# A change to a kernel

A Trainium2 kernel in Tile. Each change is traced through the code before it is run; then its result is given, and at the end why.

## The inputs

From the reference program:

~~~python
D_MODEL = 1024
BATCH = 1
SEQ = 512
DEPTH = 2
GRID_W = 64
CTX_LEN = 256
N_MIXERS = 2
N_LAYERS_A = (DEPTH + N_MIXERS - 1) // N_MIXERS
N_LAYERS_B = DEPTH // N_MIXERS
N_MOD = 6
NORM_EPS = 1e-6
CHUNK = 128
GMLP_WIDTH = 2 * D_MODEL
GMLP_GROUP_CH = 128
GMLP_GROUPS = GMLP_WIDTH // GMLP_GROUP_CH
LN_EPS = 1e-5
RWKV_HEAD = 64
RWKV_HEADS = D_MODEL // RWKV_HEAD
DECAY_LORA = 64
AAA_LORA = 64
GATE_LORA = 160
GN_EPS = 64e-5
N_DIR = 2
N_GROUPS = 4
EXPERTS_PER_GROUP = 8
N_EXPERTS = N_GROUPS * EXPERTS_PER_GROUP
EXPERT_HIDDEN = 512
TOP_K = 2
MOE_BLOCK = 128
HEAD_DIM = 64
BLOCK = 128
A_HEADS = 8
A_KV_HEADS = 2
A_WINDOW = 128
B_HEADS = 8
B_CONFIGS = ((128, 1), (512, 4), (2048, 16))
NUM_BUCKETS = 32
MAX_DISTANCE = 2048
C_HEADS = 16
C_Q_RANK = 256
C_KV_RANK = 128
C_NOPE = 64
C_ROPE = 32
C_V = 64
ROPE_THETA = 10000.0
EPS = 1e-6
A_WIDTH = A_HEADS * HEAD_DIM
A_KV_WIDTH = A_KV_HEADS * HEAD_DIM
B_WIDTH = B_HEADS * HEAD_DIM
AB_WIDTH = A_WIDTH + B_WIDTH
def setup_inputs(seed=0):
    out = dict(first_inputs(seed))
    for name, value in second_inputs(seed + 1).items():
        if name != "x":
            out[name + "_2"] = value
    return out
def setup_inputs(seed=0):
    import zlib
    import numpy as np
    out = dict(_drawn_inputs(seed))
    spreads = {}
    factors = {'ga_b_in': 4.689,
     'ga_ln_g': 3.171,
     'ga_ln_b': 8.0,
     'ga_b_out': 4.057,
     'rw_w1': 6.46,
     'rw_w2': 7.443,
     'rw_a1': 2.755,
     'rw_k_k': 2.849,
     'rw_ln_g': 2.81,
     'rw_ln_b': 8.0,
     'moe_b_grp': 4.407,
     'moe_b_exp': 7.235,
     'norm_w_2': 8.0,
     'ab_sinks_2': 8.0,
     'c_q_norm_2': 8.0,
     'c_kv_norm_2': 8.0,
     'final_norm_2': 2.817}
    for name, (base, spread) in spreads.items():
        noise = np.random.default_rng([zlib.crc32(name.encode()), seed]).standard_normal(out[name].shape)
        drawn = base * np.exp(spread * noise) if base else spread * noise
        out[name] = jnp.asarray(drawn.astype(out[name].dtype))
    for name, factor in factors.items():
        out[name] = (out[name] * factor).astype(out[name].dtype)
    return out
~~~

## The kernel

This version passes the check below. Parts that the changes do not touch are left out, as marked.

~~~python
import math
from contextlib import ExitStack
import numpy as np
import concourse.bass as bass
import concourse.tile as tile
from concourse import mybir
from concourse.masks import make_identity
F32 = mybir.dt.float32
F32R = mybir.dt.float32r
BF = mybir.dt.bfloat16
I32 = mybir.dt.int32
U32 = mybir.dt.uint32
# ... lines 13 to 18 left out
KD = D // P
# ... lines 20 to 32 left out
    K = Ctx()
    nc = tc.nc
    K.tc, K.nc, K.A, K.out, K.es = tc, nc, A, out, es
    c = es.enter_context(tc.tile_pool(name="const", bufs=1))
    K.const = c
    K.ident = c.tile([P, P], F32, name="ident")
    make_identity(nc, K.ident)
    K.nhalf = c.tile([P, 8], F32, name="nhalf")
    nc.vector.memset(K.nhalf, -0.5)
    K.dram = es.enter_context(tc.tile_pool(name="dram", bufs=1, space=DRAM))
    K.nw = 0
    K.was = ExitStack()
# ... lines 45 to 47 left out
def open_wa(K, name, n=4, raw=3, side="left"):
    K.wn = n, raw
    K.wa = K.was.enter_context(K.tc.tile_pool(name=name, bufs=1, side=side))
def half(K, src, h, n=2048, tag="wh"):
# ... lines 52 to 54 left out
def split(nc, x, hi, lo):
    nc.scalar.copy(hi, x)
# ... lines 57 to 59 left out
    def __init__(self, K, src, n=4096, pool=None):
# ... lines 61 to 81 left out
    K.x = pool.tile([P, nt, D], F32, name="xall")
# ... lines 83 to 94 left out
        self.K, self.l, self.p = K, l, p
# ... lines 96 to 108 left out
        K, l, s = self.K, self.l, self.s
# ... lines 110 to 150 left out
def bc_row(K, pool, src, n, tag, bufs=None, name=None):
# ... lines 152 to 154 left out
def mod_row(K, pool, rows, z, vec, tag, bufs=None):
    r = rows[z:z + 1, vec, :]
    return bc_row(K, pool, bass.AP(tensor=r.tensor, offset=r.offset, ap=[[0, P], [1, D]]), D, tag, bufs)
def mod_rows(K, pool, rows, vec, tag, bufs=None):
    r = rows[0:1, vec, :]
    return bc_row(K, pool, bass.AP(tensor=r.tensor, offset=r.offset, ap=[[0, P], [4 * D, 2], [1, D]]), 2 * D, tag, bufs)
def rms_T(K, pool, pp, x, t, rs, dst, tt, scale_shift, ntok=P):
# ... lines 162 to 186 left out
def rms_T2(K, pool, pp, x, rs, dst, tt, scale_shift, xn=None):
# ... lines 188 to 205 left out
def gmlp(K, ada, step, xpool):
    nc, tc, A = K.nc, K.tc, K.A
    col, rows = ada.col, ada.rows
    with tc.tile_pool(name="gm", bufs=1) as s, tc.tile_pool(name="gmt", bufs=2) as s2, \
            tc.tile_pool(name="gmp", bufs=4, space=PSUM) as p, tc.tile_pool(name="gmq", bufs=3, space=PSUM) as q:
# ... lines 211 to 215 left out
        with tc.tile_pool(name="gmh", bufs=1) as sh, ExitStack() as eu:
# ... lines 217 to 219 left out
            with tc.tile_pool(name="gmx", bufs=2) as sx:
# ... lines 221 to 283 left out
        with tc.tile_pool(name="gmo", bufs=2) as so:
            r1 = rows[0:1, GT1, :]
            for nb in range(2):
# ... lines 287 to 291 left out
                for t in range(NT):
                    vh = so.tile([P, 2, 2048], F32R, name="vh")
                    nc.scalar.copy(vh[:, 0, :], v[:, t, :])
# ... lines 295 to 302 left out
def modulated(K, xpool):
    with K.tc.tile_pool(name="ada", bufs=1) as s, K.tc.tile_pool(name="adap", bufs=1, space=PSUM) as p:
# ... lines 305 to 315 left out
def moe(K, l, nt, rows):
# ... lines 317 to 322 left out
    with tc.tile_pool(name="mo", bufs=1, side="right") as s:
# ... lines 324 to 332 left out
        with tc.tile_pool(name="mox", bufs=2) as s2, tc.tile_pool(name="mow", bufs=1) as wb, \
                tc.tile_pool(name="mop", bufs=2, space=PSUM) as p:
# ... lines 335 to 363 left out
        with tc.tile_pool(name="moc", bufs=3, side="right") as s2:
# ... lines 365 to 378 left out
def overflow(K, s, l, nt, hrow, ybuf, ov):
# ... lines 380 to 386 left out
    with tc.If(some > 0):
        with tc.tile_pool(name="ovt", bufs=2) as s2, tc.tile_pool(name="ovp", bufs=1, space=PSUM) as p:
# ... lines 389 to 394 left out
        with tc.For_i(0, NE, 1) as e:
            with tc.tile_pool(name="ovn", bufs=1) as s1:
# ... lines 397 to 399 left out
                with tc.For_i(0, n, 1) as j:
                    with tc.tile_pool(name="ovx", bufs=1) as s2, tc.tile_pool(name="ovq", bufs=2, space=PSUM) as p:
# ... lines 402 to 427 left out
            R = r2.tile([P, P], F16, name="R")
# ... lines 429 to 433 left out
def split_psum(nc, pool, ps, dst):
    nc.scalar.copy(dst[0], ps)
# ... lines 436 to 465 left out
def expert_out(K, s2, p, hT, w):
    nc = K.nc
    yo = s2.tile([P, D], F32, name="yo")
    for h in range(2):
# ... lines 470 to 472 left out
        (nc.vector.tensor_copy if h else nc.scalar.copy)(yo[:, h * 512:(h + 1) * 512], pd)
# ... lines 474 to 479 left out
def route(K, s, l, nt, rows, hrow, idx, wgt):
# ... lines 481 to 484 left out
    with tc.tile_pool(name="ro", bufs=1) as r1, tc.tile_pool(name="rt", bufs=2) as r2, \
            tc.tile_pool(name="rp", bufs=2, space=PSUM) as p:
# ... lines 487 to 509 left out
        for t in range(nt + 1):
# ... lines 511 to 519 left out
            if t > 0:
                u = t - 1
                h2T = r2.tile([P, KD, P], F32, name="h2T")
                for h in range(2):
# ... lines 524 to 526 left out
                        nc.tensor.transpose(pt[:, j, :], h2[u][:, k * P:(k + 1) * P], K.ident)
                    (nc.vector.tensor_copy if h else nc.scalar.copy)(h2T[:, 4 * h:4 * h + 4, :], pt)
                pl = p.tile([P, 36], F32, name="pl")
                for k in range(KD):
                    nc.tensor.matmul(pl, lhsT=h2T[:, k, :], rhs=wr[:, k, :], start=(k == 0), stop=(k == KD - 1))
                nc.vector.tensor_tensor(out=lg[:, u, :], in0=pl, in1=br, op=OP.add)
        nc.vector.tensor_copy(gl[:, :, 0:4], lg[:, :, 0:4])
        gm = r1.tile([P, nt, 8], F32, name="gm")
        gi = r1.tile([P, nt, 8], U32, name="gi")
        grp = r1.tile([P, nt, 1], F32, name="grp")
        for t in range(nt):
            nc.vector.max(gm[:, t, :], gl[:, t, :])
            nc.vector.max_index(gi[:, t, :], gm[:, t, :], gl[:, t, :])
        nc.vector.tensor_copy(grp, gi[:, :, 0:1])
        eg = r1.tile([P, nt, 4], F32, name="eg")
        nc.vector.tensor_tensor(out=eg, in0=lg[:, :, 0:4], in1=gm[:, :, 0:1].to_broadcast([P, nt, 4]), op=OP.subtract)
        nc.scalar.activation(eg, eg, AF.Exp)
        pg = r1.tile([P, nt, 1], F32, name="pgrp")
        nc.vector.tensor_reduce(out=pg, in_=eg, axis=mybir.AxisListType.X, op=OP.add)
        oh = r1.tile([P, nt, 4], F32, name="oh")
        nc.vector.tensor_tensor(out=oh, in0=i32_[:, None, 0:4].to_broadcast([P, nt, 4]),
                                in1=grp.to_broadcast([P, nt, 4]), op=OP.is_equal)
        el = r1.tile([P, nt, 4, EPG], F32, name="el")
        for t in range(nt):
            nc.vector.tensor_tensor(out=el[:, t], in0=lg[:, t, 4:36].rearrange("p (g j) -> p g j", j=EPG),
                                    in1=oh[:, t, :, None].to_broadcast([P, 4, EPG]), op=OP.mult)
        es = r1.tile([P, nt, EPG], F32, name="es")
        nc.vector.tensor_reduce(out=es, in_=el.rearrange("p t g j -> p t j g"), axis=mybir.AxisListType.X, op=OP.add)
        em = r1.tile([P, nt, 8], F32, name="em")
        ei = r1.tile([P, nt, 8], U32, name="ei")
        for t in range(nt):
            nc.vector.max(em[:, t, :], es[:, t, :])
            nc.vector.max_index(ei[:, t, :], em[:, t, :], es[:, t, :])
        d10 = r1.tile([P, nt, 1], F32, name="d10")
        nc.vector.tensor_tensor(out=d10, in0=em[:, :, 1:2], in1=em[:, :, 0:1], op=OP.subtract)
        nc.scalar.activation(d10, d10, AF.Exp)
        den = r1.tile([P, nt, 1], F32, name="den")
        nc.vector.scalar_tensor_tensor(den, d10, 1.0, pg, op0=OP.add, op1=OP.mult)
        nc.vector.reciprocal(wgt[:, :, 0:1], den)
        nc.vector.tensor_tensor(out=wgt[:, :, 1:2], in0=wgt[:, :, 0:1], in1=d10, op=OP.mult)
        ek = r1.tile([P, nt, 2], F32, name="ek")
        nc.vector.tensor_copy(ek, ei[:, :, 0:2])
        nc.vector.scalar_tensor_tensor(ek, grp.to_broadcast([P, nt, 2]), float(EPG), ek, op0=OP.mult, op1=OP.add)
        E = r1.tile([P, 2, nt, NE], F32, name="E")
        for k in range(2):
            nc.vector.tensor_tensor(out=E[:, k], in0=i32_[:, None, :].to_broadcast([P, nt, NE]),
                                    in1=ek[:, :, k:k + 1].to_broadcast([P, nt, NE]), op=OP.is_equal)
        Es = r1.tile([P, nt, NE], F16, name="Es")
        nc.vector.tensor_tensor(out=Es, in0=E[:, 0], in1=E[:, 1], op=OP.add)
        pr = p.tile([P, NT, NE], F32, name="pr", bufs=1)
        for t in range(nt):
            for u in range(t):
                nc.tensor.matmul(pr[:, t, :], lhsT=ones, rhs=Es[:, u, :], start=(u == 0), stop=False)
            nc.tensor.matmul(pr[:, t, :], lhsT=tri, rhs=Es[:, t, :], start=(t == 0), stop=True)
        rk = s.tile([P, 2, nt, 1], F32, name="rk")
        for k in range(2):
            tmp = r2.tile([P, nt, NE], F32, name="rtmp")
            nc.vector.tensor_tensor(out=tmp, in0=E[:, k], in1=pr[:, :nt, :], op=OP.mult)
            nc.vector.tensor_reduce(out=rk[:, k], in_=tmp, axis=mybir.AxisListType.X, op=OP.add)
        EC = s.tile([P, 2, nt, 2, NE], F16, name="EC")
        extra = s.tile([1, NE + 1], I32, name="extra")
        for k in range(2):
            for c in range(2):
                nc.vector.tensor_tensor(out=EC[:, k, :, c, :], in0=E[:, k],
                                        in1=tokid[:, c * k, :, None].to_broadcast([P, nt, NE]), op=OP.mult)
        slots(K, r2, p, nt, rk, EC, i128, idx.rearrange("p (c e) -> p c e", c=2))
        pc = p.tile([1, NE], F32, name="pc", bufs=1)
        for t in range(nt):
            nc.tensor.matmul(pc, lhsT=ones[:, 0:1], rhs=Es[:, t, :], start=(t == 0), stop=(t == nt - 1))
        cn = r1.tile([1, NE], F32, name="cn")
        nc.vector.tensor_copy(cn, pc)
        ex = r1.tile([1, NE + 1], F32, name="ex")
        nc.vector.tensor_scalar(ex[:, :NE], cn, float(P), None, op0=OP.is_gt)
        for j in range(2, nt):
            nc.vector.scalar_tensor_tensor(ex[:, :NE], cn, float(P * j), ex[:, :NE], op0=OP.is_gt, op1=OP.add)
        nc.vector.tensor_reduce(out=ex[:, NE:], in_=ex[:, :NE], axis=mybir.AxisListType.X, op=OP.max)
        nc.vector.tensor_scalar(ex[:, NE:], ex[:, NE:], 1.0, None, op0=OP.min)
        nc.vector.tensor_copy(extra, ex)
    return rk, EC, i128, extra
C = 64
# ... lines 607 to 612 stand in the diff
MU, KKC, KAC, RKC, W0C, A0C = 0, 6, 7, 8, 9, 11
def rwkv_project(K, col, per, right, pp, xpool, kD, kkD, vD):
    nc, tc, A = K.nc, K.tc, K.A
    T = NT * P
    TL = NL * P
    lx = per.tile([P, 2, 2, T], F32R, name="lxT")
    sg = per.tile([P, 2, TL], F32, name="sgT")
    cols = K.rcols
    with tc.tile_pool(name="r1", bufs=1) as sh, ExitStack() as es:
        hT = sh.tile([P, KD, T], F32, name="hT")
        with tc.tile_pool(name="rq", bufs=2, space=PSUM) as q, tc.tile_pool(name="r0", bufs=2) as s2:
            for t in range(NT):
                z = 0 if t < NL else 1
                ss = s2.tile([P, 1], F32, name="ss")
                sumsq(K, s2, K.x[:, t, :], ss)
                rs = rstd_of(K, s2, ss, 1, 1e-6, 1.0 / D)
                rms_T(K, s2, q, K.x, t, rs, hT, t, lambda k: (col[:, z, k, 0:1], col[:, z, k, 1:2]))
        xpool.close()
        xsp = right.enter_context(tc.tile_pool(name="xs", bufs=XS, side="right"))
        open_wa(K, "wa1", 2, 2, "right")
        s = es.enter_context(tc.tile_pool(name="r5", bufs=1))
        def shifted(k):
            h = hT[:, k, :]
            xx = s.tile([P, T], F32, name="xx", bufs=2)
            hl = h[:, :TL].rearrange("p (r w) -> p r w", w=64)
            xl = xx[:, :TL].rearrange("p (r w) -> p r w", w=64)
            if k < 2:
                nc.vector.tensor_tensor(out=xl[:, :, 1:], in0=hl[:, :, :-1], in1=hl[:, :, 1:], op=OP.subtract)
                nc.vector.tensor_scalar(xl[:, :, 0], hl[:, :, 0], -1.0, None, op0=OP.mult)
            elif k < 4:
                nc.vector.tensor_tensor(out=xl[:, :, :-1], in0=hl[:, :, 1:], in1=hl[:, :, :-1], op=OP.subtract)
                nc.vector.tensor_scalar(xl[:, :, 63], hl[:, :, 63], -1.0, None, op0=OP.mult)
            elif k < 6:
                nc.vector.tensor_tensor(out=xl[:, 1:, :], in0=hl[:, :-1, :], in1=hl[:, 1:, :], op=OP.subtract)
                nc.vector.tensor_scalar(xl[:, 0, :], hl[:, 0, :], -1.0, None, op0=OP.mult)
            else:
                nc.vector.tensor_tensor(out=xl[:, :-1, :], in0=hl[:, 1:, :], in1=hl[:, :-1, :], op=OP.subtract)
                nc.vector.tensor_scalar(xl[:, 7, :], hl[:, 7, :], -1.0, None, op0=OP.mult)
            if k < 4:
                nc.vector.tensor_tensor(out=xx[:, TL + 1:], in0=h[:, TL:T - 1], in1=h[:, TL + 1:], op=OP.subtract)
                nc.vector.tensor_scalar(xx[:, TL:TL + 1], h[:, TL:TL + 1], -1.0, None, op0=OP.mult)
            else:
                nc.vector.tensor_tensor(out=xx[:, TL:T - 1], in0=h[:, TL + 1:], in1=h[:, TL:T - 1], op=OP.subtract)
                nc.vector.tensor_scalar(xx[:, T - 1:], h[:, T - 1:], -1.0, None, op0=OP.mult)
            return xx
        def mix(xx, k, j, n):
            o = s.tile([P, T], F32, name="mx", bufs=4)
            nc.vector.scalar_tensor_tensor(o[:, :n], xx[:, :n], cols[:, MU + j, k:k + 1], hT[:, k, :n], op0=OP.mult, op1=OP.add)
            return o
        def halves(k, j, n):
            o = mix(shifted(k), k, j, n)
            t_ = xsp.tile([P, 2, T], F32R, name="xs")
            nc.scalar.copy(t_[:, 0, :n], o[:, :n])
            nc.vector.tensor_tensor(out=t_[:, 1, :n], in0=o[:, :n], in1=t_[:, 0, :n].bitcast(F32), op=OP.subtract)
            return t_
        def ahead(k, j, n, nxt):
            if k + XS - KD < KD:
                nxt.append(halves(k + XS - KD, j, n))
        s4 = es.enter_context(tc.tile_pool(name="r4", bufs=4))
        p = K.rp = pp.enter_context(tc.tile_pool(name="rp", bufs=6, space=PSUM))
        zero = s4.tile([P, 512], BF, name="zero", bufs=1)
        nc.vector.memset(zero, 0.0)
        bones = s4.tile([P, P], F32, name="bones", bufs=1)
        nc.vector.memset(bones, 0.0)
        for h in range(2):
            nc.vector.memset(bones[h * C:(h + 1) * C, h * C:(h + 1) * C], 1.0)
        tiny = s4.tile([P, 1], F32, name="tiny", bufs=1)
        nc.vector.memset(tiny, 1e-12)
        kh = s4.tile([P, KD], F32, name="kh", bufs=1)
        nc.vector.tensor_scalar(kh, cols[:, KKC, :], 0.5, None, op0=OP.mult)
        xv, xk, xr = [], [], []
        for c4 in range(2):
            w = W2(K, A["rw_wk"][c4])
            if c4:
                xv += [halves(k, 3, T) for k in range(XS - KD)]
            ps = [p.tile([P, 512], F32, name="ps", tag="mm") for j in range(4)]
            pr = [p.tile([P, 512], F32, name="ps", tag="mm") for j in range(2)]
            for x in pr:
                nc.tensor.matmul(x, lhsT=zero[:, :P], rhs=zero, start=True, stop=False, skip_group_check=True)
            for k in range(KD):
# ... lines 693 to 701 left out
            for j in range(4):
                c = 4 * c4 + j
                o = s4.tile([P, T], F32, name="ko")
                nc.scalar.copy(o[:, :512], ps[j])
# ... lines 706 to 717 left out
        for nb in range(2):
# ... lines 719 to 727 left out
            for t in range(NT):
                vo = s4.tile([P, T], F32, name="vo", tag="ko")[:, :512]
                (nc.vector.tensor_copy if t % 2 else nc.scalar.copy)(vo, ps[t])
                nc.scalar.dma_start(vD[t * P:(t + 1) * P, nb * 512:(nb + 1) * 512], vo)
        with tc.tile_pool(name="r3", bufs=1) as s3:
# ... lines 733 to 759 left out
            for i, x in enumerate((lw, la)):
                hi = s3.tile([P, T], F32R, name=f"lhi{i}", tag="g1" if i else "lhi")
                nc.vector.tensor_copy(hi, x)
                nc.scalar.copy(lx[:C, i, 0, :], hi[:C].bitcast(F32))
                nc.vector.tensor_copy(lx[:C, i, 1, :], hi[C:].bitcast(F32))
                nc.vector.tensor_tensor(out=x, in0=x, in1=hi.bitcast(F32), op=OP.subtract)
                nc.scalar.copy(lx[C:, i, 0, :], x[:C])
# ... lines 767 to 774 left out
def rwkv_r(K, xr, rD):
    nc, tc, A = K.nc, K.tc, K.A
    so = K.was.enter_context(tc.tile_pool(name="ro", bufs=2, side="right"))
    for c4 in range(2):
# ... lines 779 to 783 left out
        for j in range(4):
            o = so.tile([P, NL * P], F32, name="ro")
            (nc.vector.tensor_copy if j % 2 else nc.scalar.copy)(o, ps[j])
            nc.scalar.dma_start(rD[4 * c4 + j], o)
def two(a, b):
    return bass.AP(tensor=a.tensor, offset=a.offset, ap=[list(a.ap[0]), [b.offset - a.offset, 2], *[list(d) for d in a.ap[1:]]])
def rwkv_scan(K, lx, sg, xr, right, pp, rD, kD, kkD, vD, ygD):
    nc, tc, A = K.nc, K.tc, K.A
    T = NT * P
    TL = NL * P
    with tc.tile_pool(name="sc0", bufs=1) as s0, tc.tile_pool(name="sc1", bufs=1) as s1, ExitStack() as es:
        R = Ctx()
        R.s1, R.s4, R.q, R.tq, R.nq = s1, s1, K.rp, ("pn", "pn"), 2
        R.rows, R.er = ROWS0, nc.vector
        R.tags = dict(MT="ta", XR="tw", sol="tw", Vs="kT")
        R.lx, R.sg, R.rD, R.kD, R.kkD, R.vD, R.ygD = lx, sg, rD, kD, kkD, vD, ygD
        ii = s0.tile([P, C], F32, name="ii")
        nc.gpsimd.iota(ii, pattern=[[1, C]], base=0, channel_multiplier=0, allow_small_or_imprecise_dtypes=True)
        pc = s0.tile([P, 1], F32, name="pc")
        for h in range(2):
            nc.gpsimd.iota(pc[h * C:(h + 1) * C], pattern=[[0, 1]], base=0, channel_multiplier=1,
                           allow_small_or_imprecise_dtypes=True)
        R.id2 = s0.tile([P, C], F32, name="id2")
        nc.vector.tensor_scalar(R.id2, ii, pc, None, op0=OP.is_equal)
        pr = s0.tile([P, 1], F32, name="pr")
        nc.vector.tensor_scalar(pr, pc, -1.0, C - 1.0, op0=OP.mult, op1=OP.add)
        R.mR = s0.tile([P, 2, C], F32, name="mR")
        R.mL = s0.tile([P, 2, C], F32, name="mL")
        nc.vector.tensor_scalar(R.mL[:, 0], ii, pc, None, op0=OP.is_lt)
        nc.vector.tensor_scalar(R.mL[:, 1], ii, pr, None, op0=OP.is_gt)
        nc.vector.tensor_scalar(R.mR[:, 0], ii, pc, None, op0=OP.is_ge)
        nc.vector.tensor_scalar(R.mR[:C, 1], ii[:C], pr[:C], None, op0=OP.is_le)
        nc.vector.tensor_scalar(R.mR[C:, 1], ii[C:], pc[C:], None, op0=OP.is_le)
        R.mT = s0.tile([P, C], F32, name="mT")
        nc.vector.memset(R.mT, 0.0)
        for b in range(4):
            q = slice(32 * b, 32 * b + 32)
            nc.vector.tensor_scalar(R.mT[q, :32], ii[q, 32 * (b % 2):32 * (b % 2) + 32], pc[q], None, op0=OP.is_gt)
            if b % 2 == 0:
                nc.vector.memset(R.mT[q, 32:], 1.0)
        R.smask = s0.tile([P, T], BF, name="smask")
        nc.vector.memset(R.smask, 1.0)
        nc.vector.memset(R.smask.rearrange("p (c t) -> p c t", t=C)[:, :, 0], 0.0)
        R.hsel = head_sel(K, s0, "hsel")
        R.half = s0.tile([P, 6, KD], F32, name="half_c")
        cols = K.rcols
        nc.vector.tensor_scalar(R.half[:, 0:4, :], cols[:, W0C:W0C + 4, :], 0.5, None, op0=OP.mult)
        nc.vector.tensor_scalar(R.half[:, 4, :], cols[:, KAC, :], 0.5, None, op0=OP.mult)
        nc.vector.tensor_scalar(R.half[:, 5, :], cols[:, KAC, :], -0.5, 1.0, op0=OP.mult, op1=OP.add)
        R.RI, R.BK, R.AD, R.XF, R.Zx = [], [], [], [], []
        def operands(s, i):
            t = s.tile([P, 1 + 2 * NCH * 2, C], F32, name=f"BK{i}")
            nc.gpsimd.tensor_copy(t[:, 0, :], R.id2)
            R.BK.append(t)
            t = s.tile([P, 2, NCH, 2, C], F32, name=f"AD{i}")
            nc.gpsimd.memset(t, 0.0)
            R.AD.append(t)
            t = s.tile([P, 2, NCH, P], F32, name=f"XF{i}")
            nc.gpsimd.memset(t, 0.0)
            R.XF.append(t)
        def results(s, i):
            t = s.tile([P, 1 + 16, 2, C], F32, name=f"RI{i}")
            nc.gpsimd.memset(t, 0.0)
            for h in range(2):
                nc.gpsimd.tensor_copy(t[h * C:(h + 1) * C, 0, h, :], R.id2[h * C:(h + 1) * C])
            R.RI.append(t)
            t = s.tile([P, 2, 2, P], F32, name=f"Zx{i}")
            nc.vector.memset(t[C:, :, :, :C], 0.0)
            nc.vector.tensor_copy(t[C:, :, :, C:].rearrange("p a b c -> p (a b) c"), R.id2[C:, None, :].to_broadcast([C, 4, C]))
            R.Zx.append(t)
        operands(s0, 0)
        S = scan_decay(K, R, 0)
        solve(K, R, 0, S)
        rwkv_r(K, xr, rD)
        K.was.close()
        right.close()
        pp.close()
        s0 = es.enter_context(tc.tile_pool(name="sc4", bufs=1))
        R.s4, R.tags = s0, dict(MT="MT", XR="XR", sol="sol", Vs="sol")
        R.s2 = es.enter_context(tc.tile_pool(name="sc2", bufs=2))
        R.s3 = es.enter_context(tc.tile_pool(name="sc3", bufs=2))
        R.q = es.enter_context(tc.tile_pool(name="scq", bufs=1, space=PSUM))
        R.tq, R.nq = ("pp", "pq"), 1
        R.p = es.enter_context(tc.tile_pool(name="scp", bufs=1, space=PSUM))
# ... lines 868 to 883 stand in the diff
    T = NT * P
    def ch(ap_):
        return ap_.rearrange("p (c t) -> p c t", t=C)
    kT = s1.tile([P, T], F32, name="kT")
    nc.scalar.dma_start(kT, R.kD[c])
    w2 = s1.tile([P, 2, 2, P], F32, name="w2c")
    wh = s1.tile([P, 2, 2, P], F32R, name="w2h")
    wl = s1.tile([P, 2, 2, P], F32R, name="w2l")
    for i, nm in enumerate(("rw_w2", "rw_a2")):
        for h in range(2):
            nc.scalar.dma_start(w2[h * C:(h + 1) * C, i], ap(A[nm], c * P, [[D, C], [C * D, 2], [1, P]]))
    split(nc, w2, wh, wl)
# ... lines 896 to 902 stand in the diff
    S.km = km = s1.tile([P, 2, T], F32, name="km")
    L = s1.tile([P, 2, T], F32, name="L")
    S.Wt = Wt = s1.tile([P, 2, T], F32, name="Wt")
    ta = s1.tile([P, 2, T], F32, name="ta")
    for z in range(2):
        tw = s1.tile([P, T], F32, name="tw")
        for i, t_ in enumerate((tw, ta[:, z])):
            for (a, n) in ((0, 512), (512, 256)):
                ps = p.tile([P, 512], F32, name="pp", tag=R.tq[0], bufs=2)
                nc.tensor.matmul(ps[:, :n], lhsT=wh[:, i, z, :], rhs=R.lx[:, i, z, a:a + n], start=True, stop=False)
                nc.tensor.matmul(ps[:, :n], lhsT=wl[:, i, z, :], rhs=R.lx[:, i, z, a:a + n], start=False, stop=True)
                b = R.half[:, 2 * i + z, c:c + 1]
                nc.scalar.activation(t_[:, a:a + n], ps[:, :n], AF.Tanh, bias=b, scale=0.5)
        rv = (lambda t_: t_) if z == 0 else (lambda t_: t_[:, ::-1])
        nc.vector.tensor_scalar(tw, tw, EH, EH, op0=OP.mult, op1=OP.add)
        nc.vector.tensor_tensor_scan(rv(L[:, z]), R.smask, rv(tw), 0.0, OP.mult, OP.add)
        nc.scalar.activation(Wt[:, z], L[:, z], AF.Exp)
        nc.scalar.activation(L[:, z], L[:, z], AF.Exp, scale=-1.0)
        nc.scalar.activation(km[:, z], ta[:, z], AF.Identity, scale=R.half[:, 4, c:c + 1], bias=R.half[:, 5, c:c + 1])
        nc.gpsimd.tensor_tensor(out=km[:, z], in0=km[:, z], in1=kT, op=OP.mult)
        nc.vector.scalar_tensor_tensor(ta[:, z], ta[:, z], 1.0, kkh, op0=OP.add, op1=OP.mult)
    for z in range(2):
        rv = (lambda t_: t_) if z == 0 else (lambda t_: t_[:, :, ::-1])
        kc, wc, iw = rv(ch(kkh)), rv(ch(Wt[:, z])), ch(L[:, z])
        nc.vector.scalar_tensor_tensor(BK[:, z, :, 0, :], rv(ch(ta[:, z])), -2.0, rv(iw), op0=OP.mult, op1=OP.mult)
        for h in range(2):
            hs = slice(h * C, (h + 1) * C)
            nc.vector.tensor_tensor(out=AD[hs, z, :, h, 1:], in0=kc[hs, :, 1:], in1=wc[hs, :, :C - 1], op=OP.mult)
            nc.scalar.copy(AD[hs, z, :, h, 0], kc[hs, :, 0])
            nc.scalar.copy(S.WL[:, z, :, h], wc[hs, :, C - 1])
        nc.gpsimd.tensor_tensor(out=BK[:, z, :, 1, :], in0=ch(km[:, z]), in1=iw, op=OP.mult)
    S.MT = MT = R.s4.tile([P, C, 32], F32, name="MT", tag=R.tags["MT"])
    nc.gpsimd.memset(MT[:, :, 2 * NCH:], 0.0)
    for a in range(0, NCH, 4):
        ps = p.tile([P, 4, 2, C], F32, name="pp", tag=R.tq[0], bufs=2)
        for i in range(4):
            for b in range(4):
                z, g = divmod(b, 2)
                t = AD[:, z, a + i]
                t = two(t[:, :, 32 * g:32 * g + 32], t[:, :, 32 - 32 * g:64 - 32 * g]).rearrange("p g h t -> p h g t")
                nc.tensor.matmul(ps[32 * b:32 * b + 32, i], lhsT=BK[:, z, a + i, 0, 32 * g:32 * g + 32], rhs=t,
                                 start=True, stop=True, tile_position=(0, 32 * b))
        nc.vector.tensor_tensor(out=MT[:, :, 2 * a:2 * a + 8].rearrange("p t b -> p b t"), in0=ps.rearrange("p c h t -> p (c h) t"),
                                in1=R.mT[:, None, :].to_broadcast([P, 8, C]), op=OP.mult)
    return S
def scan_r(K, R, c, S):
# ... lines 949 to 955 stand in the diff
    for z in range(2):
        for h in range(2):
            hs = slice(h * C, (h + 1) * C)
            R.er.tensor_tensor(out=RH[hs, z, :, h, :], in0=rT.rearrange("p (c t) -> p c t", t=C)[hs],
                                    in1=S.Wt[:, z].rearrange("p (c t) -> p c t", t=C)[hs, :8, :], op=OP.mult)
    bsum = S.km[:, 0, :TL]
    R.er.tensor_tensor(out=bsum, in0=S.km[:, 0, :TL], in1=S.km[:, 1, :TL], op=OP.add)
    nc.vector.scalar_tensor_tensor(bsum, rT, K.rcols[:, RKC, c:c + 1], bsum, op0=OP.mult, op1=OP.mult)
    pb = p.tile([P, 512], F32, name="pb", tag=R.tq[1], bufs=R.nq)
    for t in range(NL):
        nc.tensor.matmul(pb[:, 2 * t:2 * t + 2], lhsT=bsum[:, t * P:(t + 1) * P], rhs=R.hsel, start=True, stop=True)
    S.bon = s2.tile([P, NL, 2], F32, name="bon")
# ... lines 968 to 974 stand in the diff
    def flat(t_):
        return t_.rearrange("p a b -> p (a b)")
    M = s1.tile([P, 32, 32], F32, name="Mx", tag="MX")
    nc.vector.transpose(flat(M), flat(MT[:, :32]))
    M = M.rearrange("p t s -> p s t")
    X = s1.tile([P, 32, 32], F32, name="Xx")
    nc.gpsimd.memset(flat(X), 0.0)
    nc.gpsimd.memset(flat(X)[:, 0:1024:33], 1.0)
    for e, r0, r1, nm in ((nc.vector, 0, R.rows, "sol"), (nc.gpsimd, R.rows, 31, "sop")):
        for u in range(r0, 31):
            n, m = min(u + 1, r1) - r0, 31 - u
            tmp = (s1 if r0 else R.s4).tile([P, 128 if r0 else 256], F32, name=nm, tag=R.tags.get(nm, nm))
            tv = tmp[:, :n * m].rearrange("p (a b) -> p a b", b=m)
            e.tensor_tensor(out=tv, in0=X[:, r0:r0 + n, u:u + 1].to_broadcast([P, n, m]),
                            in1=M[:, u:u + 1, u + 1:].to_broadcast([P, n, m]), op=OP.mult)
            e.tensor_tensor(out=X[:, r0:r0 + n, u + 1:], in0=X[:, r0:r0 + n, u + 1:], in1=tv, op=OP.add)
    XL = s1.tile([P, 32, 32], F32, name="XL", tag="MX")
    XR = R.s4.tile([P, 32, 32], F32, name="XR", tag=R.tags["XR"])
    nc.vector.transpose(flat(XR), flat(X))
    nc.vector.transpose(XL, X.rearrange("p r t -> p t r"))
    XLh = XL[:, :, :2 * NCH].rearrange("p t (c h) -> p h c t", h=2)
# ... lines 996 to 1002 stand in the diff
        for j in range(NCH):
            for z in range(2):
                nc.tensor.matmul(pv[q(2 * z + 1), j, :], lhsT=MT[q(2 * z), 32:, 2 * j + h], rhs=XR[q(2 * z), :, 2 * j + h],
                                 start=True, stop=True)
        for z in range(2):
            (nc.vector.tensor_copy if z else nc.scalar.copy)(V[q(2 * z + 1), h], pv[q(2 * z + 1)])
    for h in range(2):
        px = p.tile([P, NCH, 32], F32, name="px", tag=R.tq[1], bufs=R.nq)
        for j in range(NCH):
            for z in range(2):
                nc.tensor.matmul(px[q(2 * z), j, :], lhsT=V[q(2 * z + 1), h, j, :], rhs=XL[q(2 * z + 1), :, 2 * j + h],
                                 start=True, stop=True)
        for z in range(2):
            (nc.vector.tensor_copy if z else nc.scalar.copy)(XF[q(2 * h), z, :, q(2 * h + 1)], px[q(2 * z)])
def scan_chain(K, R, c, S):
    nc = K.nc
    s2, s3, p = R.s2, R.s3, R.p
    TL = NL * P
    BKI, BK, RI, RH, AD, XF, WL = S.BKI, S.BK, S.RI, S.RH, S.AD, S.XF, S.WL
    S.Y = Y = s2.tile([P, NL, P], F32, name="Y", bufs=1)
    v0 = R.vD[0:1, c * P:(c + 1) * P]
    def vsrc(tok, dims):
        return bass.AP(tensor=v0.tensor, offset=v0.offset + tok * D, ap=dims)
    S.vsrc = vsrc
    def new_sv(g):
        t_ = s3.tile([P, 2, SVN, P], F32, name="SV", bufs=2)
        for z, j in ((0, (SVN * g + 8) % NCH), (1, NCH - SVN - SVN * g)):
            nc.sync.dma_start(t_[C:, z], vsrc(j * C, [[D, C], [C * D, SVN], [1, P]]))
        return t_
    SV = new_sv(0)
    nc.gpsimd.memset(SV[:C, 0, 0], 0.0)
    nc.gpsimd.memset(SV[:C, 1, SVN - 1], 0.0)
    for i in range(NCH):
        lat = i >= 4
        nq = P if lat else C
        sl = ((i + 8) % NCH, NCH - 1 - i)
        vs = (i % SVN, SVN - 1 - i % SVN)
        pa = p.tile([P, 2, P], F32, name="pA")
        for z in range(2):
            nc.tensor.matmul(pa[:, z, :], lhsT=AD[:, z, sl[z]].rearrange("p h t -> p (h t)"),
                             rhs=two(BKI[:, 0, :], BK[:, z, sl[z], 1, :]), start=True, stop=True)
        SC2 = s3.tile([P, 2, P], F32, name="SC2")
        nc.scalar.copy(SC2[:, :, :C], pa[:, :, :C])
        nc.vector.tensor_tensor(out=SC2[:, :, C:], in0=pa[:, :, C:], in1=R.mL, op=OP.mult)
        ps = p.tile([P, 2, 2, 2, C], F32, name="pS")
        for z in range(2):
            rhs = two(RI[:, 0], RH[:, z, sl[z]]) if lat else RI[:, 0]
            nc.tensor.matmul(ps[:, z] if lat else ps[:, z, 0], lhsT=BK[:, z, sl[z]].rearrange("p o t -> p (o t)"),
                             rhs=rhs, start=True, stop=True)
        SCB = s3.tile([P, 2, 2, 2, C], F32, name="SCB")
        nc.scalar.copy(SCB[:, :, 0], ps[:, :, 0])
        if lat:
            nc.vector.tensor_tensor(out=SCB[:, :, 1], in0=ps[:, :, 1],
                                    in1=R.mR[:, :, None, :].to_broadcast([P, 2, 2, C]), op=OP.mult)
        pz = p.tile([P, 2, P], F32, name="pz")
        for z in range(2):
            nc.tensor.matmul(pz[:, z, :], lhsT=XF[:, z, sl[z], :], rhs=SC2[:, z, :], start=True, stop=True)
        Zx = R.Zx[i % 2]
        for h in range(2):
            nc.scalar.copy(Zx[:C, h], pz[h * C:(h + 1) * C])
        pg = p.tile([P, 2, 2, P], F32, name="pG")
        for h in range(2):
            for z in range(2):
                nc.tensor.matmul(pg[:, h, z, :nq], lhsT=Zx[:, h, z, :], rhs=SCB[:, z, :2 if lat else 1, h, :], start=True, stop=True)
        G = s3.tile([P, 2, 2, P], F32, name="G")
        nc.vector.tensor_tensor(out=G[:C, :, :, :C].rearrange("p h z t -> p (h z) t"),
                                in0=pg[:C, :, :, :C].rearrange("p h z t -> p (h z) t"),
                                in1=R.id2[:C, None, :].to_broadcast([C, 4, C]), op=OP.add)
        if lat:
            for h in range(2):
                hs = slice(h * C, (h + 1) * C)
                nc.vector.tensor_tensor(out=G[:C, h, :, C:], in0=pg[:C, h, :, C:],
                                        in1=two(RH[hs, 0, sl[0], h], RH[hs, 1, sl[1], h]), op=OP.add)
        nc.scalar.copy(G[C:, :, :, :nq], pg[C:, :, :, :nq])
        py = p.tile([P, 2, P], F32, name="pY")
        for z in range(2):
            for h in range(2):
                nc.tensor.matmul(py[:nq, z, h * C:(h + 1) * C], lhsT=G[:, h, z, :nq],
                                 rhs=SV[:, z, vs[z], h * C:(h + 1) * C], start=True, stop=True)
        if i + 1 < NCH:
# ... lines 1083 to 1087 left out
        if lat:
            for z in range(2):
                j = sl[z]
                o = Y[(j % 2) * C:(j % 2 + 1) * C, j // 2, :]
                if (z == 0) == (j < 4):
                    nc.scalar.copy(o, py[C:, z, :])
                else:
                    nc.vector.tensor_tensor(out=o, in0=py[C:, z, :], in1=o, op=OP.add)
def scan_finish(K, R, c, S):
# ... lines 1097 to 1107 left out
    nc.scalar.copy(gate, pgt)
# ... lines 1109 to 1135 left out
    nc.scalar.copy(yg, pt.rearrange("p t q -> p (t q)"))
    nc.sync.dma_start(R.ygD[c], yg)
def rwkv_out(K, xp, xD, ygD, rows):
    nc, tc, A = K.nc, K.tc, K.A
    load_x(K, xp, xD, NL)
    with tc.tile_pool(name="wo1", bufs=1) as s, tc.tile_pool(name="wo2", bufs=3) as s2, \
            tc.tile_pool(name="wop", bufs=4, space=PSUM) as p:
# ... lines 1143 to 1159 left out
def rwkv(K, col, rows, xpool, xp_next):
# ... lines 1161 to 1171 left out
    with tc.tile_pool(name="rper", bufs=1) as per, ExitStack() as right, ExitStack() as pp:
        K.rcols = per.tile([P, 13, KD], F32, name="rcols")
# ... lines 1174 to 1204 left out
    K.nc.vector.scalar_tensor_tensor(out, x, rs, g, op0=OP.mult, op1=OP.mult)
def norm_hT(K, s, gcol):
    tc = K.tc
    hT = s.tile([P, 2, KD, NL * P], F32R, name="hT")
    with tc.tile_pool(name="nh", bufs=2) as s2, tc.tile_pool(name="nhp", bufs=2, space=PSUM) as q:
# ... lines 1210 to 1217 left out
def early(K):
    nc, tc, A = K.nc, K.tc, K.A
    K.csD = K.dram.tile([P, NL, 2, 16], F32, name="csD")
    with tc.tile_pool(name="an", bufs=1) as sa:
# ... lines 1222 to 1225 left out
    K.taD = K.dram.tile([P, 4096], F32, name="taD")
    K.t4D = K.dram.tile([P, 1024], F32, name="t4D")
    with tc.tile_pool(name="bb", bufs=1) as b1, tc.tile_pool(name="bp", bufs=2, space=PSUM) as p:
# ... lines 1229 to 1255 left out
def swa(K):
# ... lines 1257 to 1259 left out
    with tc.tile_pool(name="sw", bufs=1) as s:
# ... lines 1261 to 1264 left out
        with tc.tile_pool(name="sh", bufs=1) as sh:
# ... lines 1266 to 1272 left out
            with tc.tile_pool(name="s2", bufs=2) as s2, tc.tile_pool(name="sp", bufs=2, space=PSUM) as p:
# ... lines 1274 to 1277 left out
                S = swa_scores(K, R, order[0])
                for i, j in enumerate(order):
                    nxt = swa_scores(K, R, order[i + 1]) if i < 7 else None
                    swa_out(K, R, j, S)
                    S = nxt
        with tc.tile_pool(name="so", bufs=1) as so, tc.tile_pool(name="op", bufs=4, space=PSUM) as p:
# ... lines 1284 to 1291 left out
def swa_keys(K, ps, dst):
    nc = K.nc
    for h in range(2):
        x = ps[h * C:(h + 1) * C]
        for u in range(2):
            d = dst[u * C:(u + 1) * C, h]
            nc.scalar.copy(d[:, 0], x)
            nc.vector.tensor_tensor(out=d[:, 1], in0=x, in1=d[:, 0].bitcast(F32), op=OP.subtract)
def swa_kv(K, R):
# ... lines 1301 to 1304 left out
    nc.scalar.copy(vT, projT(K, R, w, P, 256))
# ... lines 1306 to 1319 left out
    nc.scalar.dma_start(R.vb[1], bass.AP(tensor=v0.tensor, offset=v0.offset, ap=[[4 * 512, P], [512, 4], [1, 512]]))
def swa_scores(K, R, j):
    nc, A, s, p = K.nc, K.A, R.s, R.p
    TL = NL * P
    S = Ctx()
    B = j >= 4
    if B or j % 2 == 0:
        R.wq = W2(K, A["ab_w_q"][j - 2 if B else j // 2], 2048)
# ... lines 1328 to 1341 left out
    S.e = e = s.tile([P, 3, 2, 4, P], F32, name="e")
# ... lines 1343 to 1373 left out
    S.wt = wt = s.tile([P, nu, 2], F32, name="wt", tag="wtB" if B else "wtA")
# ... lines 1375 to 1406 left out
def swa_out(K, R, j, S):
# ... lines 1408 to 1411 left out
        R.wz = W2(K, K.A["ab_w_z"][j // 2], 2048)
# ... lines 1413 to 1419 left out
    for u in range(8 if B else 4):
# ... lines 1421 to 1432 left out
        (nc.vector.tensor_copy if n % 2 else nc.scalar.copy)(PT[:, :2 * nk], pt[:, :2 * nk])
# ... lines 1434 to 1487 left out
def mla(K):
    nc, tc, A = K.nc, K.tc, K.A
    TL = NL * P
    with tc.tile_pool(name="ml", bufs=1) as s:
        R = Ctx()
        R.s = s
        gc = s.tile([P, KD], F32, name="gc")
        nc.scalar.dma_start(gc, A["norm_w_col"][1])
        R.zs = s.tile([P, KD, TL], F32, name="zs")
        R.kp = s.tile([96, TL], F32, name="kp")
        R.mk = s.tile([P, TL], F32, name="mk")
# ... lines 1499 to 1501 left out
        K.cs = s.tile([P, NL, 2, 16], F32, name="cs")
        nc.scalar.dma_start(K.cs, K.csD)
        R.qn = s.tile([P, 3], F32, name="qn")
        nc.scalar.dma_start(R.qn, A["c_norm_col"])
        R.cT = s.tile([P, 2, 3, TL], F32R, name="cT", tag="e", bufs=2)
        with tc.tile_pool(name="m1", bufs=1) as s1:
            mla_in(K, R, norm_hT(K, s1, gc))
        with tc.tile_pool(name="m4", bufs=1) as s1:
# ... lines 1510 to 1513 left out
            with tc.tile_pool(name="a2", bufs=2) as s2, tc.tile_pool(name="ap", bufs=2, space=PSUM) as p:
                S = mla_scores(K, R, s2, p, 0)
                for j in range(8):
                    nxt = mla_scores(K, R, s2, p, j + 1) if j < 7 else None
                    mla_out(K, R, s2, p, j, S)
                    S = nxt
        with tc.tile_pool(name="so", bufs=1) as so, tc.tile_pool(name="zp", bufs=4, space=PSUM) as p:
# ... lines 1521 to 1523 left out
def mla_in(K, R, hs):
    nc, tc, A = K.nc, K.tc, K.A
    with tc.tile_pool(name="m2", bufs=2) as s2, \
            tc.tile_pool(name="mp", bufs=4, space=PSUM) as p, tc.tile_pool(name="mq", bufs=2, space=PSUM) as q:
# ... lines 1528 to 1560 left out
def mla_qkv(K, R):
# ... lines 1562 to 1566 left out
    with tc.tile_pool(name="m3", bufs=1) as s2, \
            tc.tile_pool(name="mp2", bufs=4, space=PSUM) as p, tc.tile_pool(name="mq2", bufs=2, space=PSUM) as q:
        wk = W2(K, A["c_w_kvb"], 2048)
        wq = [W2(K, A["c_w_qb"][k], 1536) for k in range(2)]
        for h in range(0, 16, 4):
            (nc.vector.tensor_copy if h % 8 else nc.scalar.copy)(k96[64:96, h:h + 4, :], R.kp[64:96, None, :].to_broadcast([32, 4, TL]))
        for t in range(NL):
            ts = slice(t * P, (t + 1) * P)
            qt = s2.tile([P, 1536], F32, name="qt")
            for nb in range(3):
# ... lines 1577 to 1579 left out
                (nc.vector.tensor_copy if nb % 2 else nc.scalar.copy)(qt[:, nb * 512:(nb + 1) * 512], ps)
# ... lines 1581 to 1583 left out
            for h2 in range(2 * t, 2 * t + 2):
# ... lines 1585 to 1587 left out
                nc.scalar.copy(k96[:C, 2 * h2 + 1, :], ps[C:])
            for nb in range(2):
                ps = p.tile([P, 512], F32, name="ps", tag="mm")
                mm3(nc, ps, c2(2, ts), wk(D + nb * 512, 512), True, True)
                nc.scalar.copy(v[:, t, nb * 512:(nb + 1) * 512], ps)
            for g in range(4):
# ... lines 1594 to 1597 left out
                (nc.vector.tensor_copy if g % 2 else nc.scalar.copy)(q96[:, 4 * g:4 * g + 4, ts], pt[:96])
# ... lines 1599 to 1622 left out
def mla_out(K, R, s2, p, j, e):
# ... lines 1624 to 1626 left out
    for b in range(NL):
        for i0 in range(0, b + 1, 2):
# ... lines 1629 to 1636 left out
            (nc.vector.tensor_copy if n % 2 else nc.scalar.copy)(PT[:, :2 * ni], pt[:, :2 * ni])
# ... lines 1638 to 1643 left out
def final_norm(K, g, dst=None):
    nc, tc = K.nc, K.tc
    with tc.tile_pool(name="fn", bufs=2) as s2:
# ... lines 1647 to 1720 left out
        K = setup(es, tc, A, out)
# ... lines 1722 to 1734 left out
def kernel(**inputs):
# ... lines 1736 to 1745 left out
    return r.results[0]["out_0"]
~~~

## The check

Each version is built for the chip and then run in the instruction-level simulator with its race detector on. The run must end, and the outputs must be finite and agree with the reference within bounds. A version can fail by a data race, a semaphore race, a deadlock, NaN or inf, wrong values, a read of memory that it has not written, or a refusal by the build. The simulator fills memory that was never written with NaN and refuses most reads of bytes that still belong to an earlier tile. Tile gives a tile its slot at its first write; tiles of one tag take their slots in the order in which the code first writes them, while other ready work may be reordered; a deadlock over slots is found when the kernel is built.

## Change 1, to the kernel above

~~~diff
--- before.py
+++ after.py
@@ -607,6 +607,7 @@
 NCH = 12
 ROWS = 10
 SVN = 2
+NB = 2
 ROWS0 = 13
 XS = 9
 EH = -0.5 * math.exp(-0.5)
@@ -868,16 +869,20 @@
         results(s0, 0)
         scan_r(K, R, 0, S)
         R.rows, R.er = ROWS, nc.gpsimd
-        operands(s0, 1)
-        results(s0, 1)
+        for i in range(1, NB):
+            operands(s0, i)
+            results(s0, i)
+        nxt = scan_decay(K, R, 1)
         for c in range(KD):
             if c + 1 < KD:
-                nxt = scan_decay(K, R, c + 1)
                 solve(K, R, c + 1, nxt)
+            if c + 1 < KD:
                 scan_r(K, R, c + 1, nxt)
+            if c + 2 < KD:
+                nn = scan_decay(K, R, c + 2)
             scan_chain(K, R, c, S)
             scan_finish(K, R, c, S)
-            S = nxt
+            S, nxt = nxt, nn
 def scan_decay(K, R, c):
     nc, A = K.nc, K.A
     s1, p = R.s1, R.q
@@ -896,7 +901,7 @@
     kkh = s1.tile([P, T], F32, name="kkh")
     nc.scalar.dma_start(kkh, R.kkD[c])
     S = Ctx()
-    S.BKI, S.AD = R.BK[c % 2], R.AD[c % 2]
+    S.BKI, S.AD = R.BK[c % NB], R.AD[c % NB]
     S.BK = BK = S.BKI[:, 1:, :].rearrange("p (z c o) t -> p z c o t", z=2, o=2)
     AD = S.AD
     S.WL = s1.tile([C, 2, NCH, 2], F32, name="WL", bufs=2)
@@ -949,7 +954,7 @@
     nc = K.nc
     s1, s2, p = R.s4, R.s2, R.q
     TL = NL * P
-    S.RI = R.RI[c % 2]
+    S.RI = R.RI[c % NB]
     S.RH = RH = S.RI[:, 1:].rearrange("p (z c) h t -> p z c h t", z=2)
     rT = s1.tile([P, TL], F32, name="rT")
     nc.scalar.dma_start(rT, R.rD[c])
@@ -968,7 +973,7 @@
     nc.vector.tensor_copy(S.bon, pb[:, :8].rearrange("p (t h) -> p t h", h=2))
 def solve(K, R, c, S):
     nc, s1, p = K.nc, R.s1, R.q
-    S.XF = XF = R.XF[c % 2]
+    S.XF = XF = R.XF[c % NB]
     MT = S.MT
     def q(b):
         return slice(32 * b, 32 * b + 32)
@@ -996,7 +1001,7 @@
     for z in range(2):
         for h in range(2):
             for g in range(2):
-                nc.scalar.copy(XF[q(2 * h + g), z, :, q(2 * h + g)], XLh[q(2 * z + g), h])
+                nc.vector.tensor_copy(XF[q(2 * h + g), z, :, q(2 * h + g)], XLh[q(2 * z + g), h])
     V = R.s4.tile([P, 2, NCH, 32], F32, name="Vs", tag=R.tags["Vs"])
     for h in range(2):
         pv = p.tile([P, NCH, 32], F32, name="pv", tag=R.tq[1], bufs=R.nq)
~~~

### Trace

1. The diff, hunk by hunk.
   - `NB = 2` is a new module constant.
   - In `rwkv_scan`, `operands` and `results` for index 1 are now called from `range(1, NB)`. `scan_decay(K, R, 1)` moves before the loop. Inside it the order becomes solve(c+1), scan_r(c+1), decay(c+2), chain(c), finish(c), with `S, nxt = nxt, nn`.
   - In `scan_decay`, `R.BK[c % NB]` and `R.AD[c % NB]` replace `c % 2`. `WL` keeps `bufs=2`.
   - In `scan_r`, `R.RI[c % NB]`; in `solve`, `R.XF[c % NB]`.
   - In `solve`, the copy from `XLh` into `XF` moves from ScalarE to VectorE.

2. Buffer counts. `operands(s0, 0)` and `results(s0, 0)` run early, and `range(1, 2)` gives only i = 1. The lists `R.BK`, `R.AD`, `R.XF` and `R.RI` therefore hold two entries each, as before. Indices `c % 2` stay in 0..1, so nothing is out of bounds, and no SBUF is added.

3. Python names in the loop.
   - Before the loop, `nxt` = decay(1) and `S` = decay(0).
   - c = 0: solve(1), scan_r(1), `nn` = decay(2), chain(0). Then S = decay(1), nxt = decay(2).
   - c = 3: solve(4), scan_r(4), nn = decay(5), chain(3). Then S = decay(4), nxt = decay(5).
   - c = 5: solve(6), scan_r(6), nn = decay(7), chain(5). Then S = decay(6), nxt = decay(7).
   - c = 6: solve(7) and scan_r(7) use decay(7); `c + 2 < KD` is 8 < 8, so `nn` keeps decay(7). Chain(6) runs, then S = decay(7).
   - c = 7: only chain(7) and finish(7). `nn` is bound at c = 0, so no name is missing, and each chain receives the S object of its own c.

4. The VectorE copy in `solve`. Its input is `XLh[q(2 * z + g), h]`, a view of an SBUF tile of [P, 32, 32] F32, and its output is a slice of the SBUF tile `XF`. Quadrants start at 0, 32, 64 and 96, and there is one tensor input, so the two-input hang condition of the Trainium skill's VectorE page does not arise. The shapes are [32, 12, 32] on both sides, as for the ScalarE copy. XL is written by `nc.vector.transpose(XL, ...)`; Tile tracks that read-after-write dependency and makes the semaphore. This place closes.

5. Single-buffer tiles of decay. Does decay(c+2) need a slot that a later instruction still holds?
   - `km`, `Wt`: one slot each. The printed readers of km(c+1) and Wt(c+1) after decay are in scan_r(c+1), which now precedes decay(c+2). Chain does not name them.
   - `MT`: one slot in `sc4`. MT(c+1) is read in solve(c+1), also before decay(c+2).
   - `kkh`, `L`, `ta`, `tw`, `kT`: last used inside their own decay in the printed lines.
   - `bon`: two slots. bon(2) is first written in scan_r(2) at c = 1, after finish(0). Closed.

6. `WL` is different: `s1.tile([C, 2, NCH, 2], ..., bufs=2)`. WL(0) and WL(1) fill both slots, and WL(2) is written by `nc.scalar.copy(S.WL[:, z, :, h], wc[hs, :, C - 1])` in decay(2), traced before chain(0). Chain unpacks WL; its use probably stands in left-out lines 1083 to 1087. Is this a slot cycle, assuming a read there?
   - WL(2) waits for chain(0)'s last read of WL(0).
   - Chain(0) waits, through `BK` and `AD`, for decay(2)'s writes of those tiles. These writes need kkh, Wt, ta, km and L, none of which needs WL(2).
   - The blocked copy holds Wt(2), but chain(0) needs no new Wt. Other ready ScalarE work, such as the AD copies for the second h and z, may go ahead of it.
   - Next trip: chain(1) needs decay(3)'s operands, hence Wt(3), hence WL(2) written, hence chain(0) finished. That order has no loop.
   So the printed dependencies form no cycle. A stall exists, but a deadlock would need the scheduler to hold ready work behind the blocked copy.

7. The persistent operand tiles. `R.BK` and `R.AD` are allocated once per index and reused by hand, so no slot wait protects their generations. Tile orders their accesses by program order. At c = 0:
   - decay(0) wrote BK[0] and AD[0].
   - decay(1), before the loop, wrote BK[1] and AD[1].
   - decay(2), traced before `scan_chain(K, R, 0, S)`, has 2 % 2 = 0. It writes `BK[:, z, :, 0, :]`, `BK[:, z, :, 1, :]` and `AD[hs, z, :, h, ...]` in the tiles of index 0.
   - chain(0) then reads `AD[:, z, sl[z]]` for the pA matmul and `BK[:, z, sl[z]]` for the pA and pS matmuls. `S.AD` and `S.BKI` of decay(0) are the same tiles.
   Does anything preserve the c = 0 contents? Chain takes views directly from S, with no copy. Decay writes every (z, chunk, role) of BK after slot 0, and the diagonal head blocks of AD. The data of head pair 0 is gone before chain(0) starts.

8. A middle trip: at c = 3, decay(5) writes index 1 and chain(3) reads index 1. At c = 5, decay(7) writes index 1 and chain(5) reads index 1. At c = 6 no decay is traced, and index 0 still holds decay(6), so chain(6) is right; chain(7) reads decay(7) at index 1. Pairs 0 to 5 of 8 are therefore computed with the operands of pair c + 2.

9. The remaining data of chain(0). XF[0] comes from solve(0) and RI[0] from scan_r(0); solve(1) and scan_r(1) touch only index 1. These belong to pair 0, whereas AD and BK belong to pair 2. The kk, k, decay and LoRA columns are selected by c, so the two pairs differ materially. G and Y mix unrelated heads.

10. Form of the error. Every read is of initialized bytes, so neither NaN from unwritten memory nor a stale-tile read arises. The overwrite is ordered by program-order dependencies, so it is no race. Overflow over 12 chunks is conceivable with a mismatched XF, but nothing printed forces it. Six of eight head pairs feed `ygD` with wrong numbers.

11. Weighing. The overwrite in step 7 is certain on every schedule that completes. The WL slot wait in step 6 has a legal schedule, and leaves deadlock as the second possibility. The forecast is a run that ends with finite outputs outside the bounds, because decay two pairs ahead uses only two operand buffers.

Verdict before the run: it gives wrong values (chance of passing: 3 in 100).

### Result

The version produced NaN or inf.

~~~text
NonfiniteError: pY_13127 has 158 nonfinite elements, 0.96435546875%
~~~

## Trying a fix

Step 7 found it: `scan_decay(K, R, c + 2)` overwrites the `BK` and `AD` that `scan_chain` still needs. `pY_13127` is a chain product of `G` and `SV`; its 158 nonfinite elements are likely step 10's overflow. That decay must follow the chain, which adds no buffers.

~~~diff
--- before.py
+++ after.py
@@ -879,7 +879,7 @@
             if c + 1 < KD:
                 scan_r(K, R, c + 1, nxt)
+            scan_chain(K, R, c, S)
             if c + 2 < KD:
                 nn = scan_decay(K, R, c + 2)
-            scan_chain(K, R, c, S)
             scan_finish(K, R, c, S)
             S, nxt = nxt, nn
~~~

The chain of pair c now reads its own `BK` and `AD` before pair c + 2 writes them, and the same holds for `WL`. The decay still precedes `scan_finish` and the next `solve`. No allocation is added. The failing version built with this decay ahead of `scan_finish`, which speaks against a slot deadlock there. The remaining risk is that the left-out lines of `scan_finish` read a persistent operand, or that the moved decay exposes another ordering fault; both look small. Chance of passing: 88 in 100.

The patched version passed the check.

The run confirms that the new order passes; it was not run on a chip. The patch cures the overwrite but gives up a part of the change: decay(c+2) is no longer traced ahead of chain(c), only ahead of finish(c). The VectorE copy and `NB` stay. That overflow made the nonfinite elements remains likely, since the run separates no pair. The lines of `scan_finish` that would show a read of `BK` or `AD` are left out; the pass speaks against such a read.

## Why change 1 failed

The rule comes from the code: `S.BKI, S.AD = R.BK[c % NB], R.AD[c % NB]` with `NB = 2`, on tiles that each index allocates once, so a decay may run at most one pair ahead of the chain. Before the change, only decay(c+1) was traced before chain(c), and that distance protected these tiles.

Step 10 left overflow as merely conceivable, but the factors are not scale-free. `tw` ends between 2·EH, about -0.607, and 0, and is summed over up to 64 tokens. So `exp(-L)` in BK can reach about e^38.8, and the `exp(L)` factors of its own pair cancel it. In chain(0) AD and BK are both pair 2's and still cancel each other, but RH and WL carry pair 0's `exp(L)` (the lines that use WL are not printed). The state is carried over 12 chunks, and fp32 overflows near e^88.7, so such growth is likely the origin.

A chip would be harmed as well: the dependencies order the overwrite before the reads. This was not run on a chip.

The trace in hindsight. Steps 7 and 8 reached the overwrite and the right count of pairs, 0 to 5. Step 11 went wrong: it forecast finite outputs. Step 10 had named overflow as conceivable, with "nothing printed forces it", but put no numbers on the operands. Step 9 listed XF and RI as pair 0's but left out WL, which has `bufs=2` and also stays pair 0's.

The printed lines `nc.vector.tensor_scalar(tw, tw, EH, EH, op0=OP.mult, op1=OP.add)`, the scan with `R.smask`, and `nc.scalar.activation(L[:, z], L[:, z], AF.Exp, scale=-1.0)` were enough to bound the inverse decay of a chunk. Beside them stands `'rw_w2': 7.443` in the inputs, which widens the spread of the decays. A recurrence of 12 chunks with uncancelled factors of that size made inf or NaN a better forecast than finite wrong values.

The second suspicion, the `WL` slot in step 6, was not met: the failing version was built and ran as far as `pY`. In the patched version WL(2) is written after chain(0) in trace order, so it does not arise.

To carry over. When a producer is moved further ahead of a consumer over tiles indexed by `c % NB`, check that the distance stays below NB at the consumer's place in the trace. If it does not, bound the size of the mismatched exponential factors over the recurrence before choosing between wrong values and overflow.
